# A change to a kernel

A Trainium2 kernel in raw Bass. Each change is traced through the code before it is run; then its result is given, and at the end why.

## The inputs

From the reference program:

~~~python
D_MODEL = 1024
BATCH = 1
SEQ = 1024
DEPTH = 1
CHUNK = 64
Q_BLOCK = 128
HEAD_DIM = D_MODEL // 16
NEG_INF = -1e30
H_A = 4
H_IDX = 4
D_IDX = HEAD_DIM // 2
TOPK_MAX = 256
H_B = 4
CONV_K = 4
H_C = 4
N_PREV_CHUNKS = 8
MAX_REL_PAST = 128
N_REL = CHUNK + MAX_REL_PAST
H_D = 4
DQ_D = HEAD_DIM // 2
W_A = H_A * HEAD_DIM
W_B = H_B * HEAD_DIM
W_C = H_C * HEAD_DIM
W_D = H_D * 2 * DQ_D
W_BRANCH = W_A
N_BRANCH = 4
COL_SIZES = (W_A, W_A, W_A, H_IDX * D_IDX, D_IDX, H_IDX,
             W_B, W_B, W_B, H_B, H_B, W_B,
             W_C, W_C, W_C,
             W_D, W_D, W_D)
C_IN = sum(COL_SIZES)
N_GROUPS = 4
EXPERTS_PER_GROUP = 8
N_EXPERTS = N_GROUPS * EXPERTS_PER_GROUP
TOP_K_INNER = 2
F_EXPERT = D_MODEL // 2
MOE_BLOCK = 128
kernel_name = 'hybrid_gated_dsa_mlstm_band_diffattn_hmoe'
_drawn_inputs = setup_inputs
def setup_inputs(seed: int = 0) -> dict:
    key = jax.random.key(seed)
    ks = jax.random.split(key, 24)
    f32 = jnp.float32
    nl = DEPTH
    def nrm(k, shape, scale):
        return jax.random.normal(k, shape, f32) * scale
    return {
        'x': nrm(ks[0], (BATCH, SEQ, D_MODEL), 1.0),
        'norm_mix_g': 1.0 + nrm(ks[1], (nl, D_MODEL), 0.01),
        'w_in': nrm(ks[2], (nl, D_MODEL, C_IN), D_MODEL ** -0.5),
        'conv_w': nrm(ks[3], (nl, CONV_K, 2 * W_B), CONV_K ** -0.5),
        'conv_b': nrm(ks[4], (nl, 2 * W_B), 0.01),
        'mlstm_i_bias': nrm(ks[5], (nl, H_B), 0.1),
        'mlstm_f_bias': jnp.linspace(3.0, 6.0, H_B, dtype=f32)[None, :] + nrm(ks[6], (nl, H_B), 0.1),
        'mlstm_norm_g': 1.0 + nrm(ks[7], (nl, W_B), 0.01),
        'relpos_bias': nrm(ks[8], (nl, H_C, N_REL), 0.1),
        'diff_lambda': nrm(ks[9], (nl, 4, DQ_D), 0.1),
        'diff_norm_g': 1.0 + nrm(ks[10], (nl, W_D), 0.01),
        'w_branch': nrm(ks[11], (nl, N_BRANCH, W_BRANCH, D_MODEL), W_BRANCH ** -0.5),
        'w_gate': nrm(ks[12], (nl, D_MODEL, N_BRANCH * D_MODEL), D_MODEL ** -0.5),
        'w_out': nrm(ks[13], (nl, D_MODEL, D_MODEL), (N_BRANCH * D_MODEL) ** -0.5),
        'norm_ffn_g': 1.0 + nrm(ks[14], (nl, D_MODEL), 0.01),
        'router_group_w': nrm(ks[15], (nl, D_MODEL, N_GROUPS), D_MODEL ** -0.5),
        'router_group_b': nrm(ks[16], (nl, N_GROUPS), 0.01),
        'router_expert_w': nrm(ks[17], (nl, D_MODEL, N_EXPERTS), D_MODEL ** -0.5),
        'router_expert_b': nrm(ks[18], (nl, N_EXPERTS), 0.01),
        'expert_w1': nrm(ks[19], (nl, N_EXPERTS, D_MODEL, F_EXPERT), D_MODEL ** -0.5),
        'expert_w3': nrm(ks[20], (nl, N_EXPERTS, D_MODEL, F_EXPERT), D_MODEL ** -0.5),
        'expert_w2': nrm(ks[21], (nl, N_EXPERTS, F_EXPERT, D_MODEL), F_EXPERT ** -0.5),
        'final_norm_g': 1.0 + nrm(ks[22], (D_MODEL,), 0.01),
    }
def setup_inputs(seed=0):
    import zlib
    import numpy as np
    out = dict(_drawn_inputs(seed))
    spreads = {}
    factors = {'norm_mix_g': 2.824,
     'conv_b': 27.349,
     'mlstm_i_bias': 64.0,
     'mlstm_norm_g': 45.869,
     'relpos_bias': 8.0,
     'diff_lambda': 4.0,
     'diff_norm_g': 27.688,
     'router_group_b': 31.801,
     'router_expert_b': 11.526,
     'final_norm_g': 31.862,
     'norm_ffn_g': 5.579}
    for name, (base, spread) in spreads.items():
        noise = np.random.default_rng([zlib.crc32(name.encode()), seed]).standard_normal(out[name].shape)
        drawn = base * np.exp(spread * noise) if base else spread * noise
        out[name] = jnp.asarray(drawn.astype(out[name].dtype))
    for name, factor in factors.items():
        out[name] = (out[name] * factor).astype(out[name].dtype)
    return out
~~~

## The kernel

This version passes the check below. Parts that the changes do not touch are left out, as marked.

~~~python
from contextlib import ExitStack
import concourse.bass as bass
from concourse import mybir
F32 = mybir.dt.float32
F32R = mybir.dt.float32r
I32 = mybir.dt.int32
U32 = mybir.dt.uint32
ALU = mybir.AluOpType
ACT = mybir.ActivationFunctionType
AX = mybir.AxisListType
P = 128
SEQ = 1024
DM = 1024
NT = SEQ // P
KC = DM // P
CH = 64
HD = 64
# ... lines 18 to 28 left out
NG, EG, NE = 4, 8, 32
FE = 512
FT = FE // P
CAP = 96
# ... lines 33 to 35 left out
T_QI, T_KI, T_QB, T_KB, T_QC, T_KC, T_QD, T_KD, T_QA, T_KA = 0, 1, 2, 4, 6, 8, 10, 12, 14, 16
# ... lines 37 to 47 left out
def chained(eng, chain):
    sem, count = chain
    def link(ins):
        count[0] += 1
        ins.then_inc(sem, 1)
        eng.wait_ge(sem, count[0])
    return link
def build(nc, a):
    ctx = ExitStack()
    with ctx:
        first = 16512
# ... lines 59 to 66 stand in the diff
        s.sb, s.sem, s.dram = sb, sem, dram
        s.dve_chain, s.act_chain, s.pool_chain = ((sem(n), [0]) for n in ("dve_chain", "act_chain", "pool_chain"))
        s.psum = ctx.enter_context(nc.psum_tensor("psum", [P, 8, 512], F32))
        s.ident = sb("ident", [P, P], 204)
        s.hT = sb("hT", [P, KC, SEQ], 0)
# ... lines 72 to 98 left out
        s.half_take8, s.take8, s.taken_mask = half_take8, take8, taken_mask
        s.h2_rows = dram("h2_rows", [SEQ, DM])
        s.shifted = dram("shifted", [P, NH, 768])
# ... lines 102 to 126 stand in the diff
    return nc
def project(nc, a, s):
    sb, sem, psum = s.sb, s.sem, s.psum
    xs = sb("xs", [P, NT, DM], 40)
# ... lines 131 to 133 left out
    rows = [sb(f"rows{i}", [NH, SEQ], 104 + 4 * i) for i in range(4)]
# ... lines 135 to 141 left out
    zeros = sb("zeros", [CAP, DM], 120)
    far = sb("far", [P, NH, 768], 144.75)
    rel = sb("rel", [P, NH, N_REL], 157)
    x_in = s.x_in
    small_in, rel_in, far_ready, far_out = sem("small_in"), sem("rel_in"), sem("far_ready"), sem("far_out")
# ... lines 147 to 153 stand in the diff
    tok_ready, tok_taken = sem("tok_ready"), sem("tok_taken")
    gate_rows = sem("gate_rows")
# ... lines 156 to 165 left out
    with nc.Block() as block:
        @block.sync
        def _(sp):
# ... lines 169 to 180 left out
            sp.dma_start(s.ys[NE * CAP:SLOTS, :].rearrange("(b p) n -> p b n", p=CAP),
                         zeros[:, :].unsqueeze(1).to_broadcast([CAP, N_OV, DM])).then_inc(s.y_stored[1], 16)
# ... lines 183 to 195 left out
        def _(pool):
            pool.memset(s.ident[:, :], 0.0).then_inc(ident_ready, 1)
# ... lines 198 to 214 left out
        def _(act):
            link = chained(act, s.act_chain)
            for t in range(NT):
                act.wait_ge(x_in[t], 16)
                nc.scalar.activation(relu[t % 2][:, :], xs[:, t, :], ACT.Square,
                                     accum_out=ssq[:, t:t + 1]).then_inc(squared, 1)
                if t < NT - 1:
                    act.wait_ge(squared, t + 1)
            act.wait_ge(mean_ready, 1)
            act.wait_ge(const_ready, 5)
            nc.scalar.activation(rstd[:, :], ssq[:, :], ACT.Sqrt, bias=eps[:, 0:1],
                                 scale=1.0 / DM).then_inc(root_ready, 1)
# ... lines 227 to 292 left out
        def _(dve):
            link = chained(dve, s.dve_chain)
            def convolve():
                dve.wait_ge(tok_ready, 3 * NT)
                dve.wait_ge(small_in, 48)
                for n in range(4):
                    dve.wait_ge(proj_taken, n + 1)
                    src = s.tT[:, T_QB + n, :]
# ... lines 301 to 356 left out
        def _(pe):
# ... lines 358 to 415 left out
            for g in range(2):
                for t in range(NT):
                    at = (g * NT + t) * NH
# ... lines 419 to 433 left out
def attend(nc, a, s):
    sb, sem, psum = s.sb, s.sem, s.psum
# ... lines 436 to 503 left out
    for kind, _, _ in units:
# ... lines 505 to 508 left out
    with nc.Block() as block:
        @block.sync
        def _(sp):
# ... lines 512 to 520 left out
        def _(pool):
# ... lines 522 to 534 left out
            def head_norm(kind, n, waits):
                sem_, value = waits
# ... lines 537 to 540 left out
                half = HD // 2
# ... lines 542 to 563 left out
        def _(act):
# ... lines 565 to 582 left out
            at, m = 0, 0
            for u in range(NU + 1):
# ... lines 585 to 610 left out
                while u and at < len(groups) and (isinstance(groups[at][0], str) or groups[at][0] < u):
                    what, g0, ng, last = groups[at]
                    act.wait_ge(pt_ready, at + 1)
                    src = psum[:, 4 + at % 2, 0:ng * P]
                    if isinstance(what, str):
                        c, t0 = g0 % 2, g0 // 2 * 4
                        dst = s.tT[:, yT_at[what] + c, t0 * P:(t0 + 4) * P]
                    else:
                        dst = pt[m % 4][:, 0:ng * P]
# ... lines 620 to 628 left out
        def _(dve):
# ... lines 630 to 727 left out
            for u in range(NU + 3):
                if 0 < u <= NU and units[u - 1][0] == "D":
                    v = u - 1
                    _, b, h = units[v]
# ... lines 732 to 783 left out
        def _(pe):
# ... lines 785 to 873 left out
            def weigh(i, m):
                u, g0, ng, last = groups[i]
# ... lines 876 to 928 left out
def mix(nc, a, s):
    sb, sem, psum = s.sb, s.sem, s.psum
# ... lines 931 to 936 left out
    wb = [sb(f"wb{n}", [P, 2, P], 184 + n) for n in range(4)]
    wb_lo = [sb(f"wb_lo{n}", [P, 2, P], 184 + n, F32R) for n in range(4)]
# ... lines 939 to 948 left out
    def steps(eng, body, last=None):
# ... lines 950 to 954 left out
    with nc.Block() as block:
        @block.sync
        def _(sp):
# ... lines 958 to 969 left out
        def _(pe):
            def body(c, d, n, first):
                bank = 4 * (n % 2)
                pe.wait_ge(w_low, c + 1)
                pe.wait_ge(w_in[n], d * 32 + 32)
                if first is None or first >= 2:
                    pe.wait_ge(up_used, c - 1)
                for h in range(2):
                    cols = slice(h * 512, (h + 1) * 512)
                    for k in range(KC):
                        if first == 0 and h == 0:
                            pe.wait_ge(h_low, k + 1)
                        for w, x in ((wg_hi[n % 2], h_hi), (wg_hi[n % 2], h_lo), (wg_lo[n], h_hi)):
                            nc.tensor.matmul(psum[:, bank + h, :], w[:, k, :], x[:, k, cols],
                                             start=(k == 0 and w is wg_hi[n % 2] and x is h_hi),
                                             stop=(k == KC - 1 and w is wg_lo[n]))
                if first is not None:
                    pe.wait_ge(h_low, KC + n + 1)
                for h in range(2):
                    for k in range(2):
                        for w, x in ((wb_hi[n % 2], y_hi[n]), (wb_hi[n % 2], y_lo[n]), (wb_lo[n], y_hi[n])):
                            ins = nc.tensor.matmul(psum[:, bank + 2 + h, :], w[:, k, :],
                                                   x[:, k, h * 512:(h + 1) * 512],
                                                   start=(k == 0 and w is wb_hi[n % 2] and x is y_hi[n]),
                                                   stop=(k == 1 and w is wb_lo[n]))
                ins.then_inc(gate_ready, 1)
            steps(pe, body)
        @block.scalar
        def _(act):
# ... lines 999 to 1004 left out
            def body(c, d, n, first):
                act.wait_ge(w_in[n], d * 32 + 32)
                if first is None or first >= 2:
                    act.wait_ge(gate_ready, c - 1)
                nc.scalar.activation(wb_hi[n % 2][:, :, :], wb[n][:, :, :], ACT.Copy)
                nc.scalar.activation(wg_hi[n % 2][:, :, :], wg[n][:, :, :], ACT.Copy).then_inc(w_high, 1)
                if first == 0:
                    for k in range(KC):
                        nc.scalar.activation(h_hi[:, k, :], s.hT[:, k, :], ACT.Copy).then_inc(h_high, 1)
                if first is not None:
                    nc.scalar.activation(y_hi[n][:, :, :], s.tT[:, yT_of[n]:yT_of[n] + 2, :],
                                         ACT.Copy).then_inc(h_high, 1)
                if first != 0:
                    gate(c - 1, (n - 1) % 4, None if first is None else first - 1)
# ... lines 1019 to 1021 left out
        def _(dve):
            def use(c, d, n, first):
                dve.wait_ge(sig_ready, c + 1)
                up = psum[:, 4 * (n % 2) + 2:4 * (n % 2) + 4, :].rearrange("p a b -> p (a b)")
# ... lines 1026 to 1028 left out
                if n:
                    dve.wait_ge(up_used, c + 1)
                    dst = prod[0][:, :] if n < 3 else mixT[:, bass.ds(d, 1), :].rearrange("p o n -> p (o n)")
                    nc.vector.tensor_tensor(dst, prod[0][:, :], prod[1][:, :], ALU.add).then_inc(summed, 1)
            def body(c, d, n, first):
                dve.wait_ge(w_high, c + 1)
                nc.vector.tensor_tensor(wb_lo[n][:, :, :], wb[n][:, :, :], wb_hi[n % 2][:, :, :].bitcast(F32),
                                        ALU.subtract)
                nc.vector.tensor_tensor(wg_lo[n][:, :, :], wg[n][:, :, :], wg_hi[n % 2][:, :, :].bitcast(F32),
                                        ALU.subtract).then_inc(w_low, 1)
                if first == 0:
                    for k in range(KC):
                        dve.wait_ge(h_high, k + 1)
                        nc.vector.tensor_tensor(h_lo[:, k, :], s.hT[:, k, :], h_hi[:, k, :].bitcast(F32),
                                                ALU.subtract).then_inc(h_low, 1)
                if first is not None:
                    dve.wait_ge(h_high, KC + n + 1)
                    nc.vector.tensor_tensor(y_lo[n][:, :, :], s.tT[:, yT_of[n]:yT_of[n] + 2, :],
                                            y_hi[n][:, :, :].bitcast(F32), ALU.subtract).then_inc(h_low, 1)
                if first == 0:
                    pass
                elif n:
                    use(c - 1, d, n - 1, None if first is None else first - 1)
                else:
                    use(c - 1, d - 1, 3, 3)
            steps(dve, body)
            use(4 * KC - 1, KC - 1, 3, 3)
def route(nc, a, s):
    sb, sem, psum = s.sb, s.sem, s.psum
    NBLK = NE + N_OV
    w_out, w_lo = sb("w_out", [P, KC, DM], 128), sb("w_out_lo", [P, KC, DM], 128, F32R)
    w_hi = sb("w_out_hi", [P, KC, DM], 0, F32R)
# ... lines 1061 to 1097 left out
    with nc.Block() as block:
        @block.sync
        def _(sp):
# ... lines 1101 to 1107 left out
            sp.dma_start(rw[:, :, :], a["w_router"]).then_inc(rw_in, 16)
            sp.dma_start(rb[:, :], a["b_router"].partition_broadcast(P)).then_inc(rw_in, 16)
            for t in range(NT):
# ... lines 1111 to 1119 stand in the diff
        def _(pool):
            link = chained(pool, s.pool_chain)
            pool.memset(eps[:, :], EPS).then_inc(const_ready, 1)
# ... lines 1123 to 1129 left out
            pool.iota(iota_c[:, :], pattern=[[1, CAP]], base=0, channel_multiplier=0, **exact)
# ... lines 1131 to 1134 left out
        def _(act):
            for k in range(KC):
                nc.scalar.activation(mix_hi[k][:, :], s.mixT[:, k, :], ACT.Copy).then_inc(w_high, 1)
            for h, k in halves:
                act.wait_ge(w_out_in[h], 16)
                cols = slice(h * 512, (h + 1) * 512)
                nc.scalar.activation(w_hi[:, k:k + 2, cols], w_out[:, k:k + 2, cols], ACT.Copy).then_inc(w_high, 1)
            for t in range(NT):
                act.wait_ge(const_ready, 4)
                act.wait_ge(summed, t + 1)
                nc.scalar.activation(rms[:, t:t + 1], ssq[:, t:t + 1], ACT.Sqrt, bias=eps[:, 0:1],
                                     scale=1.0 / DM).then_inc(rooted, 1)
                for h in range(2):
# ... lines 1148 to 1150 left out
                    nc.scalar.activation(h2T[t % 2][:, 4 * h:4 * h + 4, :].rearrange("p c n -> p (c n)"),
                                         psum[:, 4 + h, :], ACT.Copy).then_inc(h2T_taken, 1)
# ... lines 1153 to 1157 left out
        def _(dve):
            link = chained(dve, s.dve_chain)
            for k in range(KC):
                dve.wait_ge(w_high, 4 * KC + k + 1)
                nc.vector.tensor_tensor(mix_lo[:, k, :], s.mixT[:, k, :], mix_hi[k][:, :].bitcast(F32),
                                        ALU.subtract).then_inc(w_low, 1)
            for i, (h, k) in enumerate(halves):
                dve.wait_ge(w_high, 5 * KC + i + 1)
                cols = slice(h * 512, (h + 1) * 512)
                nc.vector.tensor_tensor(w_lo[:, k:k + 2, cols], w_out[:, k:k + 2, cols],
                                        w_hi[:, k:k + 2, cols].bitcast(F32), ALU.subtract).then_inc(w_low, 1)
# ... lines 1169 to 1279 left out
        def _(pe):
# ... lines 1281 to 1320 left out
            for q in range(2 * NT):
                pe.wait_ge(hot_ready, q + 1)
                nc.tensor.matmul(psum[0:CAP, 5, 0:NBLK], hot_c[q % 2][:, :], hot_b[q % 2][:, :], start=(q == 0),
# ... lines 1324 to 1393 stand in the diff
            with eng.If(used):
                body(b)
    def expert_of(eng, b):
        return eng.value_load(s.ov_i[0:1, 0, bass.ds(b, 1)], min_val=0, max_val=NE - 1)
# ... lines 1398 to 1418 stand in the diff
            def rows(j, done):
# ... lines 1420 to 1427 stand in the diff
                pool.wait_ge(idx_set, i * 2 + (j + 1))
# ... lines 1429 to 1435 stand in the diff
                pool.wait_ge(ov["idx"], b + 1)
                pool.sem_inc(idx_seen, 1)
                rows(0, ov["rows"])
                pool.wait_ge(ov["stored"], b * 16 + 16)
                pool.sem_inc(ov["go"], 1)
# ... lines 1441 to 1551 stand in the diff
    ya = [sb(f"ya{i}", [P, DM], 96 + 4 * i) for i in range(NT)]
    yb = [sb(f"yb{i}", [P, DM], 128 + 4 * i) for i in range(NT)]
    fg = sb("fg", [P, DM], 160)
    junk = sb("junk6", [P, DM], 164)
    ssq, rms, eps = sb("ssq6", [P, NT], 200), sb("rms6", [P, NT], 200.0625), sb("eps6", [P, 1], 200.125)
    fg_in, eps_set = sem("fg_in"), sem("eps_set")
    squared = s.squared
    y_in = [sem(f"y_in{t}") for t in range(NT)]
    stored = s.x_in
    summed, rooted, final = sem("summed6"), sem("rooted6"), sem("final")
    with nc.Block() as block:
        @block.sync
        def _(sp):
            sp.dma_start(fg[:, :], a["g_final"].partition_broadcast(P)).then_inc(fg_in, 16)
            for t in range(NT):
                sp.wait_ge(final, t + 1)
                sp.dma_start(a["out"][t * P:(t + 1) * P, :], ya[t][:, :]).then_inc(stored[t], 16)
            for t in range(NT):
                sp.wait_ge(stored[t], 48)
        @block.gpsimd
        def _(pool):
# ... lines 1573 to 1580 left out
        def _(act):
            act.wait_ge(eps_set, 1)
            for t in range(NT):
# ... lines 1584 to 1586 left out
                nc.scalar.activation(junk[:, :], s.x2[t][:, :], ACT.Square,
                                     accum_out=ssq[:, t:t + 1]).then_inc(squared, 1)
                act.wait_ge(squared, NT + t + 1)
                nc.scalar.activation(rms[:, t:t + 1], ssq[:, t:t + 1], ACT.Sqrt, bias=eps[:, 0:1],
                                     scale=1.0 / DM).then_inc(rooted, 1)
        @block.vector
        def _(dve):
# ... lines 1594 to 1611 left out
def laid_out(i):
# ... lines 1613 to 1616 left out
    col, at = {}, 0
# ... lines 1618 to 1621 left out
        return np.concatenate([col[n] for n in names], axis=2).transpose(1, 0, 2)
    tiles = cat("qi", "ki", "ki", "ki", "ki", "qb", "kb", "qc", "kc", "qd", "kd", "qa", "ka")
    out = {
        "x": i["x"][0],
        "g_mix": i["norm_mix_g"][0].reshape(KC, P).T,
        "if_bias": np.stack([i["mlstm_i_bias"][0], i["mlstm_f_bias"][0]], axis=1),
        "conv": np.concatenate([i["conv_w"][0], i["conv_b"]], axis=0).reshape(5, 4, P).transpose(2, 1, 0),
# ... lines 1629 to 1632 left out
        "w_gate": i["w_gate"][0].reshape(KC, P, 4, KC, P).transpose(2, 3, 1, 0, 4),
        "w_branch": i["w_branch"][0].reshape(4, 2, P, KC, P).transpose(0, 3, 2, 1, 4),
        "w_out": i["w_out"][0],
        "g_ffn": i["norm_ffn_g"][0],
# ... lines 1637 to 1645 stand in the diff
        "w_V": np.stack([cat("va", "vc"), cat("vb", "vd")]),
    }
    return {n: np.ascontiguousarray(v) for n, v in out.items()}
def kernel(**inputs):
    import numpy as np
    import concourse.bacc as bacc
    from concourse.bass_utils import run_bass_kernel_spmd
    inputs = {n: np.asarray(v) for n, v in inputs.items()}
# ... lines 1654 to 1661 left out
~~~

## The check

Each version is built for the chip and then run in the instruction-level simulator with its race detector on. The run must end, and the outputs must be finite and agree with the reference within bounds. A version can fail by a data race, a semaphore race, a deadlock, NaN or inf, wrong values, a read of memory that it has not written, or a refusal by the build. The simulator fills memory that was never written with NaN and refuses most reads of bytes that still belong to an earlier tile.

## Change 1, to the kernel above

~~~diff
--- before.py
+++ after.py
@@ -59,8 +59,12 @@
         ctx.enter_context(nc.sbuf_tensor("sbuf_room", [P, 207 * 256], F32))
         def sb(name, shape, at_kb, dt=F32):
             return nc.alloc_sbuf_tensor_at(name, shape, dt, offset=first + int(at_kb * KB))
+        early = []
         def sem(name):
-            return ctx.enter_context(nc.semaphore(name))
+            return nc.alloc_semaphore(name=name)
+        def early_sem(name):
+            early.append(sem(name))
+            return early[-1]
         def dram(name, shape, dt=F32):
             return nc.dram_tensor(name, shape, dt, kind="Internal").ap()
         s = Shared()
@@ -102,25 +106,35 @@
         s.ys = dram("ys", [SLOTS, DM])
         s.y_stored = [sem(f"y_stored{i}") for i in range(2)]
         s.x_in = [sem(f"x_in{i}") for i in range(NT)]
+        s.squared = sem("squared")
+        s.sem = early_sem
         project(nc, a, s)
         attend(nc, a, s)
+        s.sem = sem
+        spare = [sem(f"spare{i}") for i in range(8)]
+        nc.clear_and_free_semaphores(early)
+        for handle in spare:
+            nc.release_semaphore(handle)
         s.x2 = [sb(f"x2_{t}", [P, DM], 32 + 16 * (t // 2) + 4 * (t % 2)) for t in range(NT)]
         s.gates = sb("gates", [P, 2, NT], 202)
         s.row_of = sb("row_of", [P, 2 * NT], 202.125, I32)
         s.tok_of = sb("tok_of", [CAP, NE + N_OV], 202.25, I32)
         s.ov_f = sb("ov_f", [1, 2, N_OV], 202.5)
         s.ov_i = sb("ov_i", [1, 2, N_OV], 202.75, I32)
-        s.w1 = [sb(f"w1_{i}", [P, KC, FE], at) for i, at in enumerate((0, 96))]
-        s.w3 = [sb(f"w3_{i}", [P, KC, FE], at) for i, at in enumerate((16, 112))]
-        s.w2 = [sb(f"w2_{i}", [P, FT, DM], at) for i, at in enumerate((128, 160))]
-        s.w1_in, s.w3_in, s.w2_in = ([sem(f"{n}_in{i}") for i in range(2)] for n in ("w1", "w3", "w2"))
-        def load_expert(eng, e, j, which, done=None):
-            dst, src, into = {"w1": (s.w1, a["expert_w1"], s.w1_in), "w3": (s.w3, a["expert_w3"], s.w3_in),
-                              "w2": (s.w2, a["expert_w2"], s.w2_in)}[which]
-            eng.dma_start(dst[j][:, :, :], src[bass.ds(e, 1)].rearrange("o (c p) n -> p (o c) n", p=P)
-                          ).then_inc(into[j] if done is None else done, 16)
-        s.load_expert = load_expert
+        s.wa = [[sb(f"wa{j}_{q}", [P, 2, 2, FE], (0, 96)[j] + 8 * q) for q in range(4)] for j in range(2)]
+        s.wb = [[sb(f"wb{j}_{q}", [P, 2, DM], 128 + 16 * j + 8 * q) for q in range(2)] for j in range(2)]
+        s.wa_in = [[sem(f"wa_in{j}_{q}") for q in range(4)] for j in range(2)]
+        s.wb_in = [[sem(f"wb_in{j}_{q}") for q in range(2)] for j in range(2)]
+        def load_a(eng, e, j, q, done=None):
+            eng.dma_start(s.wa[j][q][:, :, :, :], a["expert_up"][bass.ds(e, 1), q].rearrange("o p c m n -> (o p) c m n")
+                          ).then_inc(s.wa_in[j][q] if done is None else done, 16)
+        def load_b(eng, e, j, q, done=None):
+            eng.dma_start(s.wb[j][q][:, :, :], a["expert_down"][bass.ds(e, 1), q].rearrange("o p f n -> (o p) f n")
+                          ).then_inc(s.wb_in[j][q] if done is None else done, 16)
+        s.load_a, s.load_b = load_a, load_b
+        print(nc.free_semaphores)
         mix(nc, a, s)
+        print(nc.free_semaphores)
         route(nc, a, s)
         experts(nc, a, s)
         combine(nc, a, s)
@@ -147,7 +161,7 @@
     w_in = [sem(f"w_in{i}") for i in range(2)]
     wk_in = sem("wk_in")
     ident_ready, const_ready = sem("ident_ready"), sem("const_ready")
-    s.squared = squared = sem("squared")
+    squared = s.squared
     mean_ready, root_ready, normed = sem("mean_ready"), sem("root_ready"), sem("normed")
     xT_ready, xT_taken = sem("xT_ready"), sem("xT_taken")
     zeros_ready = sem("zeros_ready")
@@ -1111,9 +1125,11 @@
                 sp.wait_ge(h2_ready, t + 1)
                 sp.dma_start(s.h2_rows[t * P:(t + 1) * P, :], h2[t % 2][:, :]).then_inc(h2_stored[t % 2], 16)
             sp.wait_ge(out_ready, NT)
-            s.load_expert(sp, 0, 0, "w1"), s.load_expert(sp, 0, 0, "w3")
-            s.load_expert(sp, 0, 0, "w2")
-            s.load_expert(sp, 1, 1, "w1"), s.load_expert(sp, 1, 1, "w3")
+            for j in range(2):
+                for q in range(4):
+                    s.load_a(sp, j, j, q)
+                for q in range(2):
+                    s.load_b(sp, j, j, q)
             for k in range(2):
                 sp.wait_ge(h2_stored[k], 16 * NT // 2)
         @block.gpsimd
@@ -1324,70 +1340,61 @@
                                  stop=(q == 2 * NT - 1)).then_inc(hot_used, 1)
 def experts(nc, a, s):
     sb, sem, psum = s.sb, s.sem, s.psum
-    w1, w3, w2 = s.w1, s.w3, s.w2
+    wa, wb = s.wa, s.wb
+    wa_lo = [[sb(f"wa_lo{j}_{q}", [P, 2, 2, FE], (0, 96)[j] + 8 * q, F32R) for q in range(4)] for j in range(2)]
+    wb_lo = [[sb(f"wb_lo{j}_{q}", [P, 2, DM], 128 + 16 * j + 8 * q, F32R) for q in range(2)] for j in range(2)]
+    w_hi = [sb(f"w_hi{i}", [P, 2048], 160 + 8 * i, F32R) for i in range(4)]
     xg = [sb(f"xg{i}", [CAP, DM], 40 + 4 * i) for i in range(2)]
-    xT = [sb(f"xT{i}", [P, KC, CAP], 56 + 4 * i) for i in range(2)]
-    act_ = [sb(f"gl{i}", [P, FT, CAP], 72 + 2 * i) for i in range(2)]
-    hid = [sb(f"hid{i}", [P, FT, CAP], 76 + 2 * i) for i in range(2)]
-    hid_hi = [sb(f"hid_hi{i}", [P, FT, CAP], 192 + 2 * i, F32R) for i in range(2)]
-    hid_lo = [sb(f"hid_lo{i}", [P, FT, CAP], 76 + 2 * i, F32R) for i in range(2)]
-    w2_hi = [sb(f"w2_hi{i}", [P, FT, DM], 144 + 32 * i, F32R) for i in range(2)]
-    w2_lo = [sb(f"w2_lo{i}", [P, FT, DM], 128 + 32 * i, F32R) for i in range(2)]
+    xT_hi = [sb(f"xT_hi{i}", [P, KC, CAP], 56 + 3 * i, F32R) for i in range(2)]
+    xT_lo = [sb(f"xT_lo{i}", [P, KC, CAP], 72 + 3 * i, F32R) for i in range(2)]
+    hT_hi, hT_lo = sb("hT_hi", [P, FT, CAP], 62, F32R), sb("hT_lo", [P, FT, CAP], 78, F32R)
+    xT_ov, hT_ov = sb("xT_ov", [P, KC, CAP], 56), sb("hT_ov", [P, FT, CAP], 62)
+    act_, hid = sb("gl", [CAP, FE], 192), sb("hid", [CAP, FE], 194)
     yo = [sb(f"yo{i}", [CAP, DM], 88 + 4 * i) for i in range(2)]
     idx = [sb(f"idx{i}", [CAP, 1], 200 + 0.0625 * i, I32) for i in range(2)]
     idx_set, idx_seen = sem("idx_set"), sem("idx_seen")
     xg_in = [sem(f"xg_in{i}") for i in range(2)]
-    xT_ready, xT_taken = sem("xT_ready5"), sem("xT_taken5")
-    up_done, gate_done, hid_ready, y_done = sem("up_done"), sem("gate_done"), sem("hid_ready"), sem("y_done")
-    glu_ready, glu_half, y_taken = sem("glu_ready"), sem("glu_half"), sem("y_taken")
-    w2_high, w2_low, hid_high, hid_low = sem("w2_high"), sem("w2_low"), sem("hid_high"), sem("hid_low")
+    xT_ready, xT_high, xT_low = sem("xT_ready5"), sem("xT_high"), sem("xT_low")
+    a_high, a_low, a_used = sem("a_high"), sem("a_low"), sem("a_used")
+    b_high, b_low, b_used = sem("b_high"), sem("b_low"), sem("b_used")
+    glu_ready, glu_half, hid_ready = sem("glu_ready"), sem("glu_half"), sem("hid_ready")
+    hT_ready, hT_high, hT_low, y_taken = sem("hT_ready"), sem("hT_high"), sem("hT_low"), sem("y_taken")
     y_stored = s.y_stored
     ov = {n: sem("ov_" + n) for n in ("go", "idx", "rows", "weights", "xT", "xT_taken", "up", "glu", "half",
-                                      "hid", "y", "y_taken", "stored")}
-    def transposes(j):
+                                      "hid", "hT", "hT_taken", "y", "y_taken", "stored")}
+    UP, Y = 4, 6
+    def hi_a(j, q):
+        return w_hi[(6 * j + q) % 4][:, :].rearrange("p (c m n) -> p c m n", c=2, m=2)
+    def hi_b(j, q):
+        return w_hi[(6 * (j + 1) + 4 + q) % 4][:, :].rearrange("p (f n) -> p f n", f=2)
+    def x_transposes(j):
         for c in range(KC):
             ins = nc.tensor.transpose(psum[:, c // 4, (c % 4) * CAP:(c % 4 + 1) * CAP],
                                       xg[j][:, c * P:(c + 1) * P], s.ident[0:CAP, 0:CAP])
         return ins
-    def up(bank, w, j):
+    def h_transposes():
         for f in range(FT):
-            for k in range(KC):
-                ins = nc.tensor.matmul(psum[:, bank, f * CAP:(f + 1) * CAP], w[j][:, k, f * P:(f + 1) * P],
-                                       xT[j][:, k, :], start=(k == 0), stop=(k == KC - 1))
+            ins = nc.tensor.transpose(psum[:, 2, f * CAP:(f + 1) * CAP], hid[:, f * P:(f + 1) * P],
+                                      s.ident[0:CAP, 0:CAP])
         return ins
-    def down(j):
-        for h in range(2):
-            for f in range(FT):
-                ins = nc.tensor.matmul(psum[0:CAP, 4 + h, :], hid[j][:, f, :], w2[j][:, f, h * 512:(h + 1) * 512],
-                                       start=(f == 0), stop=(f == FT - 1))
-        return ins
-    def down_split(j):
-        for f in range(FT):
-            for x, w in ((hid_hi[j], w2_hi[j]), (hid_hi[j], w2_lo[j]), (hid_lo[j], w2_hi[j])):
-                for h in range(2):
-                    ins = nc.tensor.matmul(psum[0:CAP, 4 + h, :], x[:, f, :], w[:, f, h * 512:(h + 1) * 512],
-                                           start=(f == 0 and x is hid_hi[j] and w is w2_hi[j]),
-                                           stop=(f == FT - 1 and x is hid_lo[j]))
-        return ins
-    def banks(k, rows=P):
-        return psum[0:rows, k:k + 2, :]
-    def xT_out(j):
-        return nc.scalar.activation(xT[j][:, :, :].rearrange("p (b c) n -> p b (c n)", b=2),
-                                    psum[:, 0:2, 0:4 * CAP], ACT.Copy)
-    def hidden(bank):
-        return psum[:, bank, 0:FT * CAP]
-    def of_w1(j):
-        return 2 + 4 * j
-    def of_w3(j):
-        return 3 + 4 * j
-    def flat(x):
+    def x_banks():
+        return psum[:, 0:2, 0:4 * CAP]
+    def x_flat(x):
+        return x[:, :, :].rearrange("p (b c) n -> p b (c n)", b=2)
+    def h_bank():
+        return psum[:, 2, 0:FT * CAP]
+    def h_flat(x):
         return x[:, :, :].rearrange("p f n -> p (f n)")
+    def y_banks():
+        return psum[0:CAP, Y:Y + 2, :]
     def loop(eng, body):
         for j in range(2):
-            body(0, j, True)
-        with eng.Fori(1, NE // 2) as i:
+            body(0, j, j == 0, False)
+        with eng.Fori(1, NE // 2 - 1) as i:
             for j in range(2):
-                body(i, j, False)
+                body(i, j, False, False)
+        for j in range(2):
+            body(NE // 2 - 1, j, False, j == 1)
     def overflow(eng, body):
         with eng.Fori(0, N_OV) as b:
             used = eng.value_load(s.ov_i[0:1, 1, bass.ds(b, 1)], min_val=0, max_val=1)
@@ -1398,21 +1405,29 @@
     with nc.Block() as block:
         @block.sync
         def _(sp):
-            s.load_expert(sp, 1, 1, "w2")
-            with sp.Fori(1, NE // 2) as i:
+            def refill(i, j, up, down):
+                if up:
+                    for q in range(4):
+                        sp.wait_ge(a_used, i * 8 + (4 * j - 8 + q + 1))
+                        s.load_a(sp, i * 2 + j, j, q)
+                if down:
+                    for q in range(2):
+                        sp.wait_ge(b_used, i * 4 + (2 * j - 6 + q + 1))
+                        s.load_b(sp, i * 2 + (j - 1), 1 - j, q)
+            refill(1, 0, True, False)
+            refill(1, 1, True, True)
+            with sp.Fori(2, NE // 2) as i:
                 for j in range(2):
-                    sp.wait_ge(up_done, i * 2 + (j - 1))
-                    s.load_expert(sp, i * 2 + j, j, "w1")
-                    sp.wait_ge(gate_done, i * 2 + (j - 1))
-                    s.load_expert(sp, i * 2 + j, j, "w3")
-                    sp.wait_ge(y_done, i * 2 + (j - 1))
-                    s.load_expert(sp, i * 2 + j, j, "w2")
-            sp.wait_ge(y_done, NE)
+                    refill(i, j, True, True)
+            refill(NE // 2, 0, False, True)
+            sp.wait_ge(b_used, 2 * NE)
             def body(b):
                 sp.wait_ge(ov["go"], b + 1)
                 e = expert_of(sp, b)
-                s.load_expert(sp, e, 0, "w1", ov["weights"]), s.load_expert(sp, e, 0, "w3", ov["weights"])
-                s.load_expert(sp, e, 0, "w2", ov["weights"])
+                for q in range(4):
+                    s.load_a(sp, e, 0, q, ov["weights"])
+                for q in range(2):
+                    s.load_b(sp, e, 0, q, ov["weights"])
             overflow(sp, body)
         @block.gpsimd
         def _(pool):
@@ -1420,8 +1435,8 @@
                 pool.indirect_dma_start(xg[j][:, :], None, s.h2_rows,
                                         bass.IndirectOffsetOnAxis(ap=idx[j][:, 0:1].bitcast(U32), axis=0)
                                         ).then_inc(done, 16)
-            def body(i, j, first):
-                if not first:
+            def body(i, j, start, last):
+                if not isinstance(i, int) or i > 0:
                     pool.wait_ge(xT_ready, i * 2 + (j - 1))
                     pool.wait_ge(xg_in[j], i * 16)
                 pool.tensor_copy(idx[j][:, :], s.tok_of[:, bass.ds(i * 2 + j, 1)]).then_inc(idx_set, 1)
@@ -1429,7 +1444,7 @@
                 pool.sem_inc(idx_seen, 1)
                 rows(j, xg_in[j])
             loop(pool, body)
-            pool.wait_ge(y_done, NE)
+            pool.wait_ge(b_used, 2 * NE)
             pool.sem_inc(ov["go"], 1)
             def body(b):
                 pool.tensor_copy(idx[0][:, :], s.tok_of[:, bass.ds(b + NE, 1)]).then_inc(ov["idx"], 1)
@@ -1441,111 +1456,194 @@
             overflow(pool, body)
         @block.tensor
         def _(pe):
-            def body(i, j, first):
-                pe.wait_ge(xg_in[j], i * 16 + 16)
-                if not (first and j == 0):
-                    pe.wait_ge(xT_taken, i * 2 + j)
-                transposes(j).then_inc(xT_ready, 1)
-                if not (first and j == 0):
-                    third(i * 2 + j - 1, 1 - j)
-                pe.wait_ge(xT_taken, i * 2 + (j + 1))
-                pe.wait_ge(s.w1_in[j], i * 16 + 16)
-                up(of_w1(j), w1, j).then_inc(up_done, 1)
-                if not (first and j == 0):
-                    second(i * 2 + j - 1, 1 - j, first)
-            def third(e, j):
-                pe.wait_ge(s.w3_in[j], (e - j) * 8 + 16)
-                up(of_w3(j), w3, j).then_inc(gate_done, 1)
-            def second(e, j, first):
-                pe.wait_ge(hid_low, e + 1)
-                pe.wait_ge(w2_low, e + 1)
+            def up(i, j, q):
+                pe.wait_ge(a_low, i * 8 + (4 * j + q + 1))
+                for c in range(2):
+                    k = 2 * q + c
+                    for x, w in ((xT_hi[j], hi_a(j, q)), (xT_hi[j], wa_lo[j][q]), (xT_lo[j], hi_a(j, q))):
+                        for m in range(2):
+                            ins = nc.tensor.matmul(psum[0:CAP, UP + m, :], x[:, k, :], w[:, c, m, :],
+                                                   start=(k == 0 and x is xT_hi[j] and w is not wa_lo[j][q]),
+                                                   stop=(k == KC - 1 and x is xT_lo[j]))
+                ins.then_inc(a_used, 1)
+            def down(i, j, first):
+                pe.wait_ge(hT_low, i * 2 + (j + 1))
                 if not first:
-                    pe.wait_ge(y_taken, e)
-                down_split(j).then_inc(y_done, 1)
+                    pe.wait_ge(y_taken, i * 2 + j)
+                for q in range(2):
+                    pe.wait_ge(b_low, i * 4 + (2 * j + q + 1))
+                    for c in range(2):
+                        f = 2 * q + c
+                        for x, w in ((hT_hi, hi_b(j, q)), (hT_hi, wb_lo[j][q]), (hT_lo, hi_b(j, q))):
+                            for h in range(2):
+                                ins = nc.tensor.matmul(psum[0:CAP, Y + h, :], x[:, f, :],
+                                                       w[:, c, h * 512:(h + 1) * 512],
+                                                       start=(f == 0 and x is hT_hi and w is not wb_lo[j][q]),
+                                                       stop=(f == FT - 1 and x is hT_lo))
+                    ins.then_inc(b_used, 1)
+            def body(i, j, start, last):
+                if start:
+                    pe.wait_ge(xg_in[0], 16)
+                    x_transposes(0).then_inc(xT_ready, 1)
+                pe.wait_ge(xT_low, i * 2 + (j + 1))
+                up(i, j, 0)
+                up(i, j, 1)
+                if not last:
+                    pe.wait_ge(xg_in[1 - j], i * 16 + (16 + 16 * j))
+                    x_transposes(1 - j).then_inc(xT_ready, 1)
+                up(i, j, 2)
+                up(i, j, 3)
+                if not start:
+                    down(i if j else i - 1, 1 - j, isinstance(i, int) and i * 2 + j == 1)
+                pe.wait_ge(hid_ready, i * 2 + (j + 1))
+                h_transposes().then_inc(hT_ready, 1)
             loop(pe, body)
-            third(NE - 1, 1)
-            second(NE - 1, 1, False)
+            down(NE // 2 - 1, 1, False)
             pe.wait_ge(y_taken, NE)
             def body(b):
                 pe.wait_ge(ov["rows"], b * 16 + 16)
-                transposes(0).then_inc(ov["xT"], 1)
+                x_transposes(0).then_inc(ov["xT"], 1)
                 pe.wait_ge(ov["xT_taken"], b + 1)
-                pe.wait_ge(ov["weights"], b * 48 + 48)
-                up(of_w1(0), w1, 0)
-                up(of_w3(0), w3, 0).then_inc(ov["up"], 1)
+                pe.wait_ge(ov["weights"], b * 96 + 96)
+                for k in range(KC):
+                    for m in range(2):
+                        ins = nc.tensor.matmul(psum[0:CAP, UP + m, :], xT_ov[:, k, :], wa[0][k // 2][:, k % 2, m, :],
+                                               start=(k == 0), stop=(k == KC - 1))
+                ins.then_inc(ov["up"], 1)
                 pe.wait_ge(ov["hid"], b + 1)
-                down(0).then_inc(ov["y"], 1)
+                h_transposes().then_inc(ov["hT"], 1)
+                pe.wait_ge(ov["hT_taken"], b + 1)
+                for f in range(FT):
+                    for h in range(2):
+                        ins = nc.tensor.matmul(psum[0:CAP, Y + h, :], hT_ov[:, f, :],
+                                               wb[0][f // 2][:, f % 2, h * 512:(h + 1) * 512],
+                                               start=(f == 0), stop=(f == FT - 1))
+                ins.then_inc(ov["y"], 1)
             overflow(pe, body)
         @block.scalar
         def _(act):
-            def y_out(e, j, first):
-                act.wait_ge(y_done, e + 1)
-                if not first:
-                    act.wait_ge(y_stored[j], (e + j) * 8)
-                nc.scalar.activation(yo[j][:, :], banks(4, CAP).rearrange("p a b -> p (a b)"),
-                                     ACT.Copy).then_inc(y_taken, 1)
-                act.wait_ge(y_taken, e + 1)
-                act.dma_start(s.ys[bass.ds(e * CAP, CAP), :], yo[j][:, :]).then_inc(y_stored[j], 16)
-            def high(e, j):
-                act.wait_ge(hid_ready, e + 1)
-                nc.scalar.activation(flat(hid_hi[j]), flat(hid[j]), ACT.Copy).then_inc(hid_high, 1)
-            def body(i, j, first):
+            def high_a(i, j, q, used=None):
+                act.wait_ge(s.wa_in[j][q], i * 16 + 16)
+                if used is not None:
+                    sem_, value = used
+                    act.wait_ge(sem_, value)
+                nc.scalar.activation(hi_a(j, q).rearrange("p c m n -> p (c m n)"),
+                                     wa[j][q][:, :, :, :].rearrange("p c m n -> p (c m n)"),
+                                     ACT.Copy).then_inc(a_high, 1)
+            def high_b(i, j, q, used):
+                act.wait_ge(s.wb_in[j][q], i * 16 + 16)
+                sem_, value = used
+                act.wait_ge(sem_, value)
+                nc.scalar.activation(hi_b(j, q).rearrange("p f n -> p (f n)"),
+                                     wb[j][q][:, :, :].rearrange("p f n -> p (f n)"), ACT.Copy).then_inc(b_high, 1)
+            def x_high(i, j, first):
                 act.wait_ge(xT_ready, i * 2 + (j + 1))
                 if not first:
-                    act.wait_ge(gate_done, i * 2 + (j - 1))
-                xT_out(j).then_inc(xT_taken, 1)
-                if not (first and j == 0):
-                    high(i * 2 + j - 1, 1 - j)
-                act.wait_ge(s.w2_in[j], i * 16 + 16)
-                nc.scalar.activation(w2_hi[j][:, :, :], w2[j][:, :, :], ACT.Copy).then_inc(w2_high, 1)
-                act.wait_ge(up_done, i * 2 + (j + 1))
+                    act.wait_ge(a_used, i * 8 + (4 * j - 4))
+                nc.scalar.activation(x_flat(xT_hi[j]), x_banks(), ACT.Copy).then_inc(xT_high, 1)
+            def y_out(i, j, first):
+                act.wait_ge(b_used, i * 4 + (2 * j + 2))
                 if not first:
-                    act.wait_ge(glu_half, i * 2 + (j - 1))
-                nc.scalar.activation(flat(act_[j]), hidden(of_w1(j)), ACT.Sigmoid).then_inc(glu_ready, 1)
-                if not (first and j == 0):
-                    y_out(i * 2 + j - 1, 1 - j, first)
+                    act.wait_ge(y_stored[j], (i + j) * 16)
+                nc.scalar.activation(yo[j][:, :], y_banks().rearrange("p a b -> p (a b)"), ACT.Copy).then_inc(y_taken, 1)
+                act.wait_ge(y_taken, i * 2 + (j + 1))
+                act.dma_start(s.ys[bass.ds((i * 2 + j) * CAP, CAP), :], yo[j][:, :]).then_inc(y_stored[j], 16)
+            def body(i, j, start, last):
+                early = isinstance(i, int) and i == 0
+                late = isinstance(i, int) and i == NE // 2 - 1
+                if start:
+                    x_high(0, 0, True)
+                    for q in range(4):
+                        high_a(0, 0, q)
+                    x_high(0, 1, True)
+                    high_a(0, 1, 0, (a_used, 3))
+                ni, nj = (i, 1) if j == 0 else (i + 1, 0)
+                act.wait_ge(a_used, i * 8 + (4 * j + 4))
+                if not start:
+                    act.wait_ge(hid_ready, i * 2 + j)
+                nc.scalar.activation(act_[:, :], psum[0:CAP, UP, :], ACT.Sigmoid).then_inc(glu_ready, 1)
+                if not last:
+                    high_a(ni, nj, 1, (a_used, i * 8 + (4 * j + 4)))
+                    high_a(ni, nj, 2, None if start else (b_used, i * 4 + (2 * j - 2 + 1)))
+                    high_a(ni, nj, 3, None if start else (b_used, i * 4 + (2 * j - 2 + 2)))
+                if not start:
+                    y_out(i if j else i - 1, 1 - j, early)
+                act.wait_ge(hT_ready, i * 2 + (j + 1))
+                if not start:
+                    act.wait_ge(b_used, i * 4 + 2 * j)
+                nc.scalar.activation(h_flat(hT_hi), h_bank(), ACT.Copy).then_inc(hT_high, 1)
+                for q in range(2):
+                    high_b(i, j, q, (a_used, i * 8 + (4 * j + 4) + (0 if last else q + 1)))
+                if not (late or last):
+                    x_high(i + 1, j, False)
+                    high_a(i + 1, j, 0, (a_used, i * 8 + (4 * j + 4 + 3)))
             loop(act, body)
-            high(NE - 1, 1)
-            y_out(NE - 1, 1, False)
+            y_out(NE // 2 - 1, 1, False)
             for j in range(2):
                 act.wait_ge(y_stored[j], 16 * (NE // 2 + j))
             def body(b):
                 act.wait_ge(ov["xT"], b + 1)
-                xT_out(0).then_inc(ov["xT_taken"], 1)
+                nc.scalar.activation(x_flat(xT_ov), x_banks(), ACT.Copy).then_inc(ov["xT_taken"], 1)
                 act.wait_ge(ov["up"], b + 1)
-                nc.scalar.activation(flat(act_[0]), hidden(of_w1(0)), ACT.Sigmoid).then_inc(ov["glu"], 1)
+                nc.scalar.activation(act_[:, :], psum[0:CAP, UP, :], ACT.Sigmoid).then_inc(ov["glu"], 1)
+                act.wait_ge(ov["hT"], b + 1)
+                nc.scalar.activation(h_flat(hT_ov), h_bank(), ACT.Copy).then_inc(ov["hT_taken"], 1)
                 act.wait_ge(ov["y"], b + 1)
-                nc.scalar.activation(yo[0][:, :], banks(4, CAP).rearrange("p a b -> p (a b)"),
+                nc.scalar.activation(yo[0][:, :], y_banks().rearrange("p a b -> p (a b)"),
                                      ACT.Copy).then_inc(ov["y_taken"], 1)
                 act.wait_ge(ov["y_taken"], b + 1)
                 act.dma_start(s.ys[bass.ds((b + NE) * CAP, CAP), :], yo[0][:, :]).then_inc(ov["stored"], 16)
             overflow(act, body)
         @block.vector
         def _(dve):
-            def glu(j, half, done, value):
-                nc.vector.tensor_tensor(flat(act_[j]), hidden(of_w1(j)), flat(act_[j]), ALU.mult).then_inc(half, 1)
+            def glu(half, value):
+                nc.vector.tensor_tensor(act_[:, :], psum[0:CAP, UP, :], act_[:, :], ALU.mult).then_inc(half, 1)
                 dve.wait_ge(half, value)
-                return nc.vector.tensor_tensor(flat(hid[j]), hidden(of_w3(j)), flat(act_[j]), ALU.mult)
-            def hidden_rows(e, j, first):
-                dve.wait_ge(glu_ready, e + 1)
-                dve.wait_ge(gate_done, e + 1)
-                if not first:
-                    dve.wait_ge(y_done, e)
-                glu(j, glu_half, hid_ready, e + 1).then_inc(hid_ready, 1)
-                dve.wait_ge(hid_high, e + 1)
-                nc.vector.tensor_tensor(flat(hid_lo[j]), flat(hid[j]), flat(hid_hi[j]).bitcast(F32),
-                                        ALU.subtract).then_inc(hid_low, 1)
-            def body(i, j, first):
-                if not (first and j == 0):
-                    hidden_rows(i * 2 + j - 1, 1 - j, first)
-                dve.wait_ge(w2_high, i * 2 + (j + 1))
-                nc.vector.tensor_tensor(w2_lo[j][:, :, :], w2[j][:, :, :], w2_hi[j][:, :, :].bitcast(F32),
-                                        ALU.subtract).then_inc(w2_low, 1)
+                return nc.vector.tensor_tensor(hid[:, :], psum[0:CAP, UP + 1, :], act_[:, :], ALU.mult)
+            def low_a(i, j, q):
+                dve.wait_ge(a_high, i * 8 + (4 * j + q + 1))
+                nc.vector.tensor_tensor(wa_lo[j][q][:, :, :, :].rearrange("p c m n -> p (c m n)"),
+                                        wa[j][q][:, :, :, :].rearrange("p c m n -> p (c m n)"),
+                                        hi_a(j, q).rearrange("p c m n -> p (c m n)").bitcast(F32),
+                                        ALU.subtract).then_inc(a_low, 1)
+            def low_b(i, j, q):
+                dve.wait_ge(b_high, i * 4 + (2 * j + q + 1))
+                nc.vector.tensor_tensor(wb_lo[j][q][:, :, :].rearrange("p f n -> p (f n)"),
+                                        wb[j][q][:, :, :].rearrange("p f n -> p (f n)"),
+                                        hi_b(j, q).rearrange("p f n -> p (f n)").bitcast(F32),
+                                        ALU.subtract).then_inc(b_low, 1)
+            def x_low(i, j):
+                dve.wait_ge(xT_high, i * 2 + (j + 1))
+                nc.vector.tensor_tensor(x_flat(xT_lo[j]), x_banks(), x_flat(xT_hi[j]).bitcast(F32),
+                                        ALU.subtract).then_inc(xT_low, 1)
+            def body(i, j, start, last):
+                late = isinstance(i, int) and i == NE // 2 - 1
+                if start:
+                    x_low(0, 0)
+                    for q in range(4):
+                        low_a(0, 0, q)
+                    x_low(0, 1)
+                    low_a(0, 1, 0)
+                ni, nj = (i, 1) if j == 0 else (i + 1, 0)
+                dve.wait_ge(glu_ready, i * 2 + (j + 1))
+                if not start:
+                    dve.wait_ge(hT_ready, i * 2 + j)
+                glu(glu_half, i * 2 + (j + 1)).then_inc(hid_ready, 1)
+                if not last:
+                    for q in range(1, 4):
+                        low_a(ni, nj, q)
+                dve.wait_ge(hT_high, i * 2 + (j + 1))
+                nc.vector.tensor_tensor(h_flat(hT_lo), h_bank(), h_flat(hT_hi).bitcast(F32),
+                                        ALU.subtract).then_inc(hT_low, 1)
+                for q in range(2):
+                    low_b(i, j, q)
+                if not (late or last):
+                    x_low(i + 1, j)
+                    low_a(i + 1, j, 0)
             loop(dve, body)
-            hidden_rows(NE - 1, 1, False)
             def body(b):
                 dve.wait_ge(ov["glu"], b + 1)
-                glu(0, ov["half"], ov["hid"], b + 1).then_inc(ov["hid"], 1)
+                glu(ov["half"], b + 1).then_inc(ov["hid"], 1)
             overflow(dve, body)
 def combine(nc, a, s):
     sb, sem = s.sb, s.sem
@@ -1637,9 +1735,9 @@
         "w_router": np.concatenate([i["router_group_w"][0], i["router_expert_w"][0]], axis=1)
         .reshape(KC, P, NG + NE).transpose(1, 0, 2),
         "b_router": np.concatenate([i["router_group_b"][0], i["router_expert_b"][0]]),
-        "expert_w1": i["expert_w1"][0],
-        "expert_w3": i["expert_w3"][0],
-        "expert_w2": i["expert_w2"][0],
+        "expert_up": np.stack([i[n][0].reshape(NE, 4, 2, P, FE) for n in ("expert_w1", "expert_w3")],
+                              axis=4).transpose(0, 1, 3, 2, 4, 5),
+        "expert_down": i["expert_w2"][0].reshape(NE, 2, 2, P, DM).transpose(0, 1, 3, 2, 4),
         "g_final": i["final_norm_g"],
         "w_gates12": cat("ob", "wi", "ib", "fb"),
         "w_T": tiles.reshape(P, KC, NTT, P).transpose(2, 0, 1, 3),
~~~

### Trace

1. The hunks, in order.
 - `build`: `sem` becomes `nc.alloc_semaphore`; a new `early_sem` collects handles.
 - `squared` is moved up. `project` and `attend` take `early_sem`. Then come 8 spares, `clear_and_free_semaphores(early)`, release of the spares, and prints around `mix`.
 - Weights become `wa` (two sides of four 8 KiB pieces), `wb` (two sides of two), `load_a` and `load_b`.
 - `project`: `squared` comes from `s`.
 - `route`: twelve weight loads instead of five.
 - `experts`: sync, pool, PE, ACT and DVE are rewritten. PSUM banks 0-1 hold x transposes, 2 holds h, 4-5 up, 6-7 y. `w_hi` has four slots.
 - `laid_out`: `expert_up`, `expert_down`.

2. Layout. `expert_up` stacks to (NE,4,2,128,2,512) and is transposed to (NE,4,128,2,2,512). `load_a` gives [128,2,2,512], 8 KiB per partition, and its row is (2q+c)·128+p, which is the `k = 2 * q + c` of `up`. `expert_down` gives (NE,2,128,2,1024), with f=2q+c. Both fit.

3. SBUF. `wa0` 0-32, `wa1` 96-128, `wb` 128-160, `w_hi` 160-192, `act_` 192-194, `hid` 194-196, `xT_hi` 56-62, `hT_hi` 62-63.5, `xT_lo` 72-78, `hT_lo` 78-79.5, `yo` 88-96, `xg` 40-48. `x2` holds 32-40, 48-56, 64-72 and 80-88. Nothing collides. In `route`, `wb1` now covers 144-160, where `w_out` and its low part lie. `sp.wait_ge(out_ready, NT)` stands before the loads, as it did for 128-144, and the printed lines show no later reader there.

4. Does the four-slot `w_hi` ring reuse a slot too soon? a(0,0) takes slots 0,1,2,3; a(0,1) takes 2,3,0,1; b(0,0) takes 2,3; a(1,0) takes 0,1,2,3; b(0,1) takes 0,1.
 - a(0,1) q0 waits `(a_used, 3)`, the end of slot 2; q1 to q3 follow a wait on 4.
 - b(0,0) waits 5 and 6, the ends of a(0,1) q0 and q1.
 - a(1,0) q0 waits 7, q1 waits 8, q2 and q3 wait `b_used` 1 and 2.
 - b(0,1) waits 9 and 10. a(1,1) q0 waits 11, q1 waits 12, q2 waits `b_used` 3.
 - The last b(15,1) waits 128.
 Matmuls complete in program order, as the Trainium skill's tensor engine page states, so an increment on the last one covers a piece. The ring holds.

5. Refills. `refill(1,0)` waits `a_used` 1 to 4; `refill(1,1)` waits 5 to 8, then `b_used` 1, 2 for expert 2. `refill(2,0)` waits `b_used` 3, 4 for expert 3; `refill(16,0)` waits 59, 60 for expert 31. Each names the previous user of its slot. `2 * NE` = 64 is the final `b_used`.

6. PSUM. The next `x_transposes` follow `xT_low` for the current expert, which follows ACT's `xT_high`. The next `up` follows `hid_ready`, after DVE's reads of banks 4 and 5. `h_transposes` follow `down` and its `hT_low`; the first has no earlier reader. `down` waits `y_taken` i·2+j, and only (0,0) skips it. No bank has two engines at once.

7. Does PE, ACT or DVE block? ACT body (0,0) stops at `high_b` on `a_used` 5, 6. PE needs `a_low` 5, 6, which DVE makes from `a_high` 5 and 6, already issued. `x_high(1,0)` needs `xT_ready` 3, which PE makes after `up(0,1,1)` and `xg_in[0]` 32; pool gathers that after `xT_ready` 1. `high_a(1,0,0)` needs `a_used` 7. Body (1,0) repeats with counts 8 higher. Body (14,1) makes x and a q0 for (15,1), body (15,0) makes q1 to q3, and `last` makes none. It ends.

8. Other reuse. `x_high(i+1,j)` waits for all of `up(i,j)`. `hid` is rewritten after `hT_ready`, `act_` after `hid_ready`, `hT_hi` after `b_used` i·4+2j. `yo[1]` waits (0+1)·16 first, the zero-row store; the final waits are 256 and 272. Overflow weights are six loads, 96 per block, and `go` follows `stored`.

9. Flags and operands. `start` holds for k=0, `xT_hi`, and not the low weight, once in each of two banks. Each output is [96,512] FP32, one bank. The DVE subtractions take at most one PSUM input.

10. Semaphore recycling. `squared`, `x_in`, `y_stored` and the chains are made with `sem`, so later counts such as `NT + t + 1` survive the clear. The next question is what orders `nc.clear_and_free_semaphores(early)` against new users of those numbers. The printed code puts no barrier or wait between the clear and `mix`. Engines run separate streams and meet only through semaphores, the Trainium skill's architecture page states. An engine that does not issue the clear may enter `mix` first.

11. Do the spares cover it? They are taken before the clear and released after it, so a last-in-first-out free list gives them out first. `mix` uses `w_in[0..3]`, `w_high`, `w_low`, `h_high`, `h_low`, `gate_ready`, `sig_ready`, `up_used` and `summed`: twelve names counted from zero, against 8 spares. Their creation is in left-out lines, as is the number of other free semaphores. With last-in-first-out, four or more come from `early`, and an increment on them, such as a `w_in` DMA on the sync queue, is not ordered with the clear. With first-in-first-out, older free numbers might serve.

12. `route` and later are different: the clearing engine has passed `mix`'s block by then, if block ends join the engines, as the cross-block reuse of SBUF already requires. Only `mix` is exposed.

13. Weighing. The expert pipeline closes on every count; its riskiest access, the `w_hi` reuse, closes by step 4. The recycling of cleared semaphores remains, with eight spares for about twelve names and prints that show the free list still under study. The forecast is an increment or wait in `mix` unordered with the clear, with a pass quite possible if the allocator hands out other numbers.

Verdict before the run: it fails with a semaphore race (chance of passing: 47 in 100).

### Result

The version failed with a semaphore race.

~~~text
SemaphoreRace: SP (I-5910) increments semaphore 126:wgb_in0 from 0 to 16 but is not ordered after Pool (I-5846), which cleared it: on hardware the increment may land before that and be discarded.
~~~

## Trying a fix

Steps 10 and 11 found this: `wgb_in0`, likely a weight semaphore of `mix`, received recycled number 126; SP's I-5910 raises it unordered with Pool's clear I-5846. The spares do not order it. Every engine must wait behind the clear; `pool_chain` survives it and costs no semaphore.

~~~diff
--- before.py
+++ after.py
@@ -114,4 +114,22 @@
         spare = [sem(f"spare{i}") for i in range(8)]
         nc.clear_and_free_semaphores(early)
+        clear_chain, clear_count = s.pool_chain
+        clear_count[0] += 1
+        with nc.Block() as block:
+            @block.gpsimd
+            def _(pool):
+                pool.sem_inc(clear_chain, 1)
+            @block.sync
+            def _(sp):
+                sp.wait_ge(clear_chain, clear_count[0])
+            @block.tensor
+            def _(pe):
+                pe.wait_ge(clear_chain, clear_count[0])
+            @block.scalar
+            def _(act):
+                act.wait_ge(clear_chain, clear_count[0])
+            @block.vector
+            def _(dve):
+                dve.wait_ge(clear_chain, clear_count[0])
         for handle in spare:
             nc.release_semaphore(handle)
~~~

Pool raises `pool_chain` after its clear, and the other four engines wait for that count before `mix`, so whichever number the allocator returns is ordered after the clear. The Python count rises with it, so later links stay in step, and no semaphore is added. The remaining risks are that the checker does not order `sem_inc` behind the clear, and a fault in `route` or `experts` that this message hid. A pass is more likely than not. Chance of passing: 72 in 100.

The patched version passed the check.

The pass shows that the added block, which holds the other four engines behind the clear, removes the race. It does not tell the block's waits from the block's own end, which step 12 guesses joins the engines. The patched version was not run on a chip. "Every engine must wait" is too strong: numbers never cleared need no wait. That `wgb_in0` belongs to `mix` stays a guess at left-out lines. Recycling is kept; what is given up is any engine's entry to `mix` ahead of Pool's clear. By the code the spares and both prints could now go; that was not run.

## Why change 1 failed

The rule is the message's: an increment by a new user of a cleared number has to be ordered after the clear of its semaphore, and the skill's architecture page adds that engines synchronize only through semaphores. Before the change, `ctx.enter_context(nc.semaphore(name))` kept each number until the kernel's end, so nothing was cleared between `attend` and `mix`.

A chip could be harmed: the increment may be discarded, and if the semaphore is `w_in[0]`, `pe.wait_ge(w_in[n], d * 32 + 32)` would then stay short (not run).

The trace in hindsight. Step 10 decided it: it found the clear with no barrier and named engines entering `mix` first; step 11 likely picked the right victim, a `w_in` DMA on the sync queue.

Step 11's "against 8 spares" is a wrong count: `wa_in` (8) and `wb_in` (4) take twelve numbers between the release and `mix`, so if released numbers come out first, none of the eight is left, and all twelve that it counts for `mix` come from elsewhere.

Steps 11 and 12 rested on left-out lines or guesses: `mix`'s allocations, the free list's order and block ends. The runs settle that a cleared number was used again unordered, very likely in `mix`, and that the patched version's added block before `mix` is enough for the check; they do not settle the order of the list. The counts of steps 4, 5, 7 and 8 recount correctly, except that step 7's "counts 8 higher" holds only for the `a_` semaphores: `xT_ready` rises by 2 and `xg_in` by 16.

To carry over. When a change clears and reuses semaphore numbers mid-kernel, count every allocation between the clear and the next ordering point, and check that each number used there either was not cleared or is used only by instructions ordered after the clear.
